# A change to a kernel

A Trainium2 kernel in raw Bass. Each change is traced through the code before it is run; then its result is given, and at the end why.

## The inputs

From the reference program:

~~~python
D_MODEL = 1024
BATCH = 1
SEQ = 512
DEPTH = 1
CHUNK = 64
MEM_LEN = 256
HEAD_DIM = 64
SB_HEADS = 8
SB_WIDTH = SB_HEADS * HEAD_DIM
POOL_WINDOWS = (2, 4, 8, 16)
POOL_GROUPS = 4
POOL_GROUP_DIM = 64
POOL_WIDTH = POOL_GROUPS * POOL_GROUP_DIM
X_HEADS = 4
X_WIDTH = X_HEADS * HEAD_DIM
N_BRANCH = 3
IN_COLS = 3 * SB_WIDTH + POOL_WIDTH + X_WIDTH + N_BRANCH * D_MODEL
Q_BLOCK = 128
N_GROUPS = 4
EXPERTS_PER_GROUP = 4
N_EXPERTS = N_GROUPS * EXPERTS_PER_GROUP
TOP_K = 2
EXPERT_FF = 512
EPS = 1e-6
kernel_name = "stickbreak_pool_memxattn_hiermoe_trunk"
_drawn_inputs = setup_inputs
def setup_inputs(seed: int = 0) -> dict:
    key = jax.random.key(seed)
    ks = jax.random.split(key, 24)
    f = jnp.float32
    L, D = DEPTH, D_MODEL
    def nrm(k, shape, fan_in):
        return jax.random.normal(k, shape, f) * (fan_in ** -0.5)
    def gain(k, shape):
        return 1.0 + 0.02 * jax.random.normal(k, shape, f)
    return {
        "x": jax.random.normal(ks[0], (BATCH, SEQ, D), f),
        "mem": jax.random.normal(ks[1], (BATCH, MEM_LEN, D), f),
        "norm_mix": gain(ks[2], (L, D)),
        "norm_mem": gain(ks[3], (L, D)),
        "w_in": nrm(ks[4], (L, D, IN_COLS), D),
        "w_pool": nrm(ks[5], (L, POOL_GROUPS, POOL_GROUP_DIM, POOL_GROUP_DIM), POOL_GROUP_DIM),
        "pool_scale": gain(ks[6], (L, POOL_WIDTH)),
        "w_kv_mem": nrm(ks[7], (L, D, 2 * X_WIDTH), D),
        "w_up_sb": nrm(ks[8], (L, SB_WIDTH, D), SB_WIDTH),
        "w_up_pool": nrm(ks[9], (L, POOL_WIDTH, D), POOL_WIDTH),
        "w_up_x": nrm(ks[10], (L, X_WIDTH, D), X_WIDTH),
        "w_out": nrm(ks[11], (L, D, D), D),
        "norm_ffn": gain(ks[12], (L, D)),
        "w_group": nrm(ks[13], (L, D, N_GROUPS), D),
        "b_group": 0.01 * jax.random.normal(ks[14], (L, N_GROUPS), f),
        "w_router": nrm(ks[15], (L, D, N_EXPERTS), D),
        "b_router": 0.01 * jax.random.normal(ks[16], (L, N_EXPERTS), f),
        "w_gate": nrm(ks[17], (L, N_EXPERTS, D, EXPERT_FF), D),
        "w_up": nrm(ks[18], (L, N_EXPERTS, D, EXPERT_FF), D),
        "w_down": nrm(ks[19], (L, N_EXPERTS, EXPERT_FF, D), EXPERT_FF),
        "norm_final": gain(ks[20], (D,)),
    }
def setup_inputs(seed=0):
    import zlib
    import numpy as np
    out = dict(_drawn_inputs(seed))
    spreads = {}
    factors = {'norm_mix': 2.848,
     'norm_mem': 8.0,
     'pool_scale': 11.289,
     'b_group': 35.248,
     'b_router': 52.688,
     'norm_final': 8.689,
     'norm_ffn': 8.0}
    for name, (base, spread) in spreads.items():
        noise = np.random.default_rng([zlib.crc32(name.encode()), seed]).standard_normal(out[name].shape)
        drawn = base * np.exp(spread * noise) if base else spread * noise
        out[name] = __import__('jax').numpy.asarray(drawn.astype(out[name].dtype))
    for name, factor in factors.items():
        out[name] = (out[name] * factor).astype(out[name].dtype)
    return out
~~~

## The kernel

This version passes the check below. Parts that the changes do not touch are left out, as marked.

~~~python
from contextlib import ExitStack
import concourse.bass as bass
from concourse import mybir
F32 = mybir.dt.float32
F32R = mybir.dt.float32r
BF16 = mybir.dt.bfloat16
I32 = mybir.dt.int32
U32 = mybir.dt.uint32
ALU = mybir.AluOpType
ACT = mybir.ActivationFunctionType
AX_X = mybir.AxisListType.X
P = 128
EPS = 1e-6
BIG = 1e30
NEG = -float(2 ** 100)
D = 1024
S = 512
MEM = 256
DH = 64
HEADS = 8
XHEADS = 4
SBW = 512
PW = 256
XW = 256
NG, EPG, NE, FF = 4, 4, 16, 512
KD = D // P
TB = S // P
MB = MEM // P
COL_K, COL_V, COL_U, COL_QX, COL_G = 512, 1024, 1536, 1792, 2048
SCALE = DH ** -0.5
OVER = (2 * S - 1) // P
TILES = NE + OVER
SLOT_TILES = TILES + 1
NO_ROW = 4 * S
CW = 2048
SPLIT = 3
RAW = 3
RAW_MOE = 12
RAW_OVER = 6
IN_FLIGHT = 4
FULL = 64
C_KM, C_VM, C_QX, C_U, C_V, C_PAIR = 0, 1, 2, 3, 4, 6
C_MERGE = C_PAIR + HEADS // 2
PER_DP = 6
C_OUT = C_MERGE + PER_DP * (KD // 2)
C_MOE = C_OUT + 4
PER_E = 6
C_OVER = C_MOE + PER_E * NE
assert PER_DP % SPLIT == 0 and PER_E % SPLIT == 0 and RAW_MOE == 2 * PER_E and NE % 2 == 0
ZOFF = {0: 0, 1: 512, 3: 896, 2: 1024}
ZN = {sb: S - P * sb for sb in range(TB)}
ZW = 1280
def stage_map(base):
    at = {}
    o = base
    for name, size in (("const", 9216), ("ring_hi", 4 * CW * SPLIT), ("ring_lo", 4 * CW * SPLIT),
                       ("raw", 4 * CW * RAW), ("m", 98304), ("t", 30720)):
        at[name] = o
        o += size
    at["end"] = o
    return at
def build_trunk(nc, x, mem, norm_mix, norm_mem, w_in, w_pool, pool_scale, w_kv_mem, w_up_sb,
# ... lines 63 to 68 left out
    def sb(name, shape, dt, region, offset=None):
        size = 1
        for n in shape[1:]:
            size *= n
        size *= 2 if dt == BF16 else 4
        if offset is None:
            offset = cursor.get(region, 0)
            cursor[region] = offset + (size + 31) // 32 * 32
        return nc.alloc_sbuf_tensor_at(name, shape, dt, offset=at[region] + offset)
    KB = 1024
    ident = sb("ident", [P, P], F32, "const")
    identb = sb("identb", [P, P], BF16, "const")
    negmask = sb("negmask", [P, P], BF16, "const")
    tri_f = sb("tri_f", [P, P], F32, "const")
    negtri = sb("negtri", [P, P], F32R, "const")
    negones = sb("negones", [P, P], F32R, "const")
    rank_tri = sb("rank_tri", [P, P], BF16, "const")
    ones_b = sb("ones_b", [P, P], BF16, "const")
    gain_rows = sb("gain_rows", [2 * KD + 2, P], F32, "const")
    gains = sb("gains", [P, 2 * KD + 2], F32, "const")
    wr = sb("wr", [P, KD, NG + NE], F32, "const")
    bias_bc = sb("bias_bc", [P, NG + NE], F32, "const")
    pos = sb("pos", [P, 16], F32, "const")
    inv_n = sb("inv_n", [P, 2, 16], F32, "const")
    wp = sb("wp", [P, 2, P], F32, "const")
    ss = sb("ss", [P, 16], F32, "const")
    rstd = sb("rstd", [P, 16], F32, "const")
# ... lines 96 to 109 left out
    before = sb("before", [P, NE, NE], F32, "const")
# ... lines 111 to 117 left out
    x_col = [sb(f"x_col{b}", [P, 1], I32, "const") for b in range(2)]
    y_col = [sb(f"y_col{b}", [P, 1], I32, "const") for b in range(2)]
    lgs = sb("lgs", [P, TB, NG + NE], F32, "const")
    ex = sb("ex", [P, TB, 8], F32, "const")
    sm = [sb(f"sm{i}", [P, TB], F32, "const") for i in range(8)]
    assert cursor["const"] <= at["ring_hi"] - at["const"], cursor
    ring_hi = sb("ring_hi", [P, SPLIT, CW], F32R, "ring_hi", 0)
    ring_lo = sb("ring_lo", [P, SPLIT, CW], F32R, "ring_lo", 0)
# ... lines 126 to 167 left out
    sig = sb("sig", [P, 3, 2, S], F32, "t", 0)
    merged = sb("merged", [P, 2, S], F32, "t", 12 * KB)
    branch = sb("branch", [P, 2, S], F32, "t", 16 * KB)
    gffn_bc = sb("gffn_bc", [P, D], F32, "t", 24 * KB)
    x2 = sb("x2", [P, TB, D], F32, "m", 0)
    h2 = sb("h2", [P, TB, D], F32, "m", 16 * KB)
    h2T = sb("h2T", [P, TB, KD, P], F32, "t", 0)
    rt = [sb(f"rt{i}", [P, TB, NE], F32, "t", 16 * KB + 256 * i) for i in range(16)]
    onehot_b = sb("onehot_b", [P, TB, NE], BF16, "t", 20 * KB)
    cmp_t = sb("cmp_t", [P, OVER, NE], F32, "t", 21 * KB)
    picked = sb("picked", [P, 2, TB, NE], F32, "t", 22 * KB)
    picked_slot = sb("picked_slot", [P, 2, TB, NE], F32, "t", 22 * KB + 512)
    at_part = sb("at_part", [P, 2 * TB, P], BF16, "m", 48 * KB)
# ... lines 181 to 203 left out
    ps = nc.alloc_psum_tensor("ps", [P, 8 * 512], F32)
    def bank(b, n=1):
        return ps[:, 512 * b:512 * (b + n)]
    h2_rows = nc.dram_tensor("h2_rows", [S, D], F32, kind="Internal").ap()
    y_rows = nc.dram_tensor("y_rows", [2 * S, D], F32, kind="Internal").ap()
    ctx = ExitStack()
    with ctx:
        sems = {}
        def sem(name):
            sems[name] = ctx.enter_context(nc.semaphore(name))
            return sems[name]
        consts_ready = sem("consts_ready")
        consts_mem = sem("consts_mem")
        gain_in = sem("gain_in")
# ... lines 218 to 220 left out
        small_in = sem("small_in")
# ... lines 222 to 231 left out
        gains_ps = sem("gains_ps")
        gains_ready = sem("gains_ready")
# ... lines 234 to 277 left out
        x2_half = sem("x2_half")
        x2_ready = sem("x2_ready")
        o_ps = sem("o_ps")
        gffn_in = sem("gffn_in")
        gfin_in = sem("gfin_in")
        h2_ready = sem("h2_ready")
        h2T_ps = sem("h2T_ps")
        h2T_a = sem("h2T_a")
        h2T_v = sem("h2T_v")
        lg_ps = sem("lg_ps")
        r_max = sem("r_max")
        r_exp = sem("r_exp")
        onehot_ready = sem("onehot_ready")
        rank_ps = sem("rank_ps")
        route_ready = sem("route_ready")
# ... lines 293 to 300 left out
        xe_in = [sem("xe_in0"), sem("xe_in1")]
# ... lines 302 to 318 left out
        def raw_slot(c):
            c0 = c[0]
            if c0 < C_MOE:
                return raw_a[:, c0 % RAW, :], raw_full[c0 % RAW]
            s = (c0 - C_MOE) % RAW_MOE if c0 < C_OVER else (c0 - C_OVER) % RAW_OVER
            return raw_moe[s], raw_full[s]
        def raw_count(c):
            c0, i, per = c
            if c0 < C_MOE:
                n, ring = c0 // RAW + 1, RAW
            else:
                m = c0 - C_MOE if c0 < C_OVER else c0 - C_OVER
                ring = RAW_MOE if c0 < C_OVER else RAW_OVER
                s = m % ring
                n = (len(range(s, C_MOE, RAW)) if s < RAW else 0) + m // ring + 1
                if c0 >= C_OVER:
                    n += (C_OVER - C_MOE) // RAW_MOE
            return FULL * n if i is None else FULL * n + i * (FULL * (per // ring))
        def upto(c, less=0):
            c0, i, per = c
            n = c0 + 1 - less
            return n if i is None else n + i * per
        def split_hi(act, c, width=CW):
            buf, full = raw_slot(c)
            act.wait_ge(full, raw_count(c))
            if c[0] >= SPLIT or c[1] is not None:
                act.wait_ge(chunk_used, upto(c, SPLIT))
            act.activation(ring_hi[:, c[0] % SPLIT, 0:width], buf[:, 0:width], ACT.Copy).then_inc(hi_ready, 1)
        def split_lo(dve, c, width=CW):
            buf, _ = raw_slot(c)
            s = c[0] % SPLIT
            dve.wait_ge(hi_ready, upto(c))
            dve.tensor_tensor(ring_lo[:, s, 0:width], buf[:, 0:width],
                              ring_hi[:, s, 0:width].bitcast(F32), ALU.subtract).then_inc(lo_ready, 1)
        def K(c0, i=None, per=0):
            return (c0, i, per)
        def after(eng, c):
            eng.wait_ge(chunk_used, upto(c))
        def width_of(c0):
            if C_MERGE <= c0 < C_OUT:
                return (CW, CW, CW, CW // 2, CW // 4, CW // 4)[(c0 - C_MERGE) % PER_DP]
            return CW
        def three(pe, out_ap, l_hi, l_lo, r_hi, r_lo, start, stop):
            pe.matmul(out_ap, l_hi, r_hi, start=start, stop=False, skip_group_check=True)
            pe.matmul(out_ap, l_hi, r_lo, start=False, stop=False, skip_group_check=True)
            return pe.matmul(out_ap, l_lo, r_hi, start=False, stop=stop, skip_group_check=True)
        @block.sync
        def _(sp):
            sp.dma_start(gain_rows[0:KD, :], norm_mix[0].rearrange("(k p) -> k p", p=P)).then_inc(gain_in, 16)
            sp.dma_start(gain_rows[KD:2 * KD, :], norm_mem[0].rearrange("(k p) -> k p", p=P)).then_inc(gain_in, 16)
            sp.dma_start(gain_rows[2 * KD:2 * KD + 2, :], pool_scale[0].rearrange("(k p) -> k p", p=P)).then_inc(gain_in, 16)
            sp.dma_start(memn[:, :, :], mem[0].rearrange("(b p) d -> p b d", p=P)).then_inc(mem_in, 16)
            def load(c, pieces):
                buf, full = raw_slot(c)
                for (a, b, shape), src in pieces:
                    dst = buf[:, a:b].rearrange("p (k n) -> p k n", k=shape)
                    sp.dma_start(dst, src).then_inc(full, FULL // len(pieces))
            def rows(w, k0, k1, c0, c1):
                return w[k0 * P:k1 * P, c0:c1].rearrange("(k p) n -> p k n", p=P)
            win = w_in[0]
# ... lines 379 to 406 left out
            for i in range(4):
                half, kh = divmod(i, 2)
                sp.wait_ge(lo_ready, C_OUT + i - RAW + 1)
                load(K(C_OUT + i), [((0, CW, 4), rows(w_out[0], 4 * kh, 4 * kh + 4, half * 512, half * 512 + 512))])
            def expert_in(c, i, e):
                k0 = 2 * i * P
                load(c, [((0, CW // 2, 2), w_gate[0, e, k0:k0 + 2 * P, :].rearrange("(k p) n -> p k n", p=P)),
                         ((CW // 2, CW, 2), w_up[0, e, k0:k0 + 2 * P, :].rearrange("(k p) n -> p k n", p=P))])
            def expert_out(c, i, e):
                k0 = 2 * i * P
                load(c, [((0, CW, 2), w_down[0, e, k0:k0 + 2 * P, :].rearrange("(k p) n -> p k n", p=P))])
            def in_flight(c):
                c = K(c[0] - IN_FLIGHT, c[1], c[2])
                sp.sem_inc(sp_free, 1)
                sp.wait_ge(raw_slot(c)[1], raw_count(c))
                sp.sem_inc(sp_free, 1)
# ... lines 423 to 426 left out
                else:
                    after(sp, K(C_OUT - 1))
                expert_in(K(C_MOE + i), i, 0)
            for i in range(4):
                if i == 3:
                    sp.wait_ge(h2_out, 16 * TB)
                    sp.wait_ge(h2T_ps, TB)
                expert_in(K(C_MOE + 4 + i), i, 1)
            expert_out(K(C_MOE + 8), 0, 0)
            sp.wait_ge(lg_ps, 1)
            expert_out(K(C_MOE + 9), 1, 0)
            with sp.Fori(0, NE // 2 - 1) as j:
                for n in range(2):
                    e = sp.snap(j * 2 + n)
                    for i in range(4):
                        c = K(C_MOE + 10 + PER_E * n + i, j, RAW_MOE)
                        sp.wait_ge(lo_ready, upto(c, RAW_MOE))
                        in_flight(c)
                        if n == 0 and i == 1:
                            sp.wait_ge(route_ready, 1)
                        expert_in(c, i, e + 2)
                    for i in range(2):
                        c = K(C_MOE + 14 + PER_E * n + i, j, RAW_MOE)
                        sp.wait_ge(lo_ready, upto(c, RAW_MOE))
                        in_flight(c)
                        expert_out(c, i, e + 1)
            for i in range(2):
# ... lines 454 to 469 left out
            for t in range(TB):
                sp.wait_ge(res_ready, t + 1)
                sp.dma_start(out[0, t * P:(t + 1) * P, :], x2[:, t, :]).then_inc(out_done, 16)
            sp.wait_ge(out_done, 16 * TB)
        @block.gpsimd
        def _(pool):
            n_step = [0]
            def step(ins):
                n_step[0] += 1
                ins.then_inc(consts_mem, 1)
                pool.wait_ge(consts_mem, n_step[0])
# ... lines 481 to 509 left out
            for g in range(4):
                lo = DH * (g % 2)
                pool.dma_start(wp[lo:lo + DH, g // 2, lo:lo + DH], w_pool[0, g]).then_inc(small_in, 16)
            pool.dma_start(wr[:, :, 0:NG], w_group[0].rearrange("(k p) n -> p k n", p=P)).then_inc(small_in, 16)
            pool.dma_start(wr[:, :, NG:NG + NE], w_router[0].rearrange("(k p) n -> p k n", p=P)).then_inc(small_in, 16)
            pool.dma_start(bias_bc[:, 0:NG], b_group[0:1, :].broadcast_to([P, NG])).then_inc(small_in, 16)
            pool.dma_start(bias_bc[:, NG:NG + NE], b_router[0:1, :].broadcast_to([P, NE])).then_inc(small_in, 16)
            pool.wait_ge(b_used, 3)
            pool.dma_start(gffn_bc[:, :], norm_ffn[0:1, :].broadcast_to([P, D])).then_inc(gffn_in, 16)
            after(pool, K(C_OUT - 1))
            pool.dma_start(x2[:, :, :], x[0].rearrange("(t p) d -> p t d", p=P)).then_inc(xres_in, 16)
            for t in range(TB):
                pool.wait_ge(h2_ready, t + 1)
                pool.dma_start(h2_rows[t * P:(t + 1) * P, :], h2[:, t, :]).then_inc(h2_out, 16)
            after(pool, K(C_OUT + 3))
            for b in range(2):
# ... lines 526 to 529 left out
            def x_load(tile, b, n):
                if n is not None:
                    pool.wait_ge(xe_ps, n)
                    pool.sem_inc(pool_free, 1)
                pool.tensor_copy(x_col[b][:, :], x_row[:, bass.ds(tile, 1)]).then_inc(x_col_set, 1)
                pool.wait_ge(x_col_set, tile + 1)
                pool.sem_inc(pool_free, 1)
                pool.indirect_dma_start(xe[b][:, :], None, h2_rows[:, :],
                                        bass.IndirectOffsetOnAxis(x_col[b][:, :].bitcast(U32), 0),
                                        bounds_check=S - 1, oob_is_err=False).then_inc(xe_in[b], 16)
            def y_store(tile, b, before):
                pool.wait_ge(y_a, tile + 1)
                pool.wait_ge(y_v, tile + 1)
                pool.sem_inc(pool_free, 1)
                pool.tensor_copy(y_col[b][:, :], y_row[:, bass.ds(tile, 1)]).then_inc(y_col_set, 1)
                pool.wait_ge(y_col_set, tile + 1)
                pool.sem_inc(pool_free, 1)
                pool.indirect_dma_start(y_rows[:, :], bass.IndirectOffsetOnAxis(y_col[b][:, :].bitcast(U32), 0),
                                        ye[b][:, :], None, bounds_check=2 * S - 1, oob_is_err=False).then_inc(y_out[b], 16)
                if before is not None:
                    pool.wait_ge(y_out[1 - b], 16 * before)
                    pool.sem_inc(ye_free, 1)
# ... lines 552 to 579 left out
        def _(act):
            def root(cols, n):
                act.wait_ge(ss_ready, n)
                act.activation(std[:, cols], ss[:, cols], ACT.Sqrt, scale=1.0 / D, bias=eps_c[:, :]) \
                   .then_inc(std_ready, cols.stop - cols.start)
# ... lines 585 to 611 left out
            def proj_hi(n, ahead, dst, src):
                if ahead is not None:
                    split_hi(act, K(ahead))
                if dst is not None:
                    after(act, K((C_KM, C_VM, C_QX, C_U, C_V + 1)[n - 1]))
                    act.activation(dst, src, ACT.Copy).then_inc(proj_h, 1)
# ... lines 618 to 621 left out
            def qk_hi(n, b):
                if n % 2:
                    after(act, K(C_PAIR + n // 2))
                else:
                    act.wait_ge(q_ps, n // 2 + 1)
                dst = (k_hi if n % 2 else q_hi)[:, n // 2 % 2, :]
                act.activation(dst, bank(b), ACT.Copy, scale=1.0 if n % 2 else SCALE).then_inc(qk_h, 1)
            def cross_exp(r):
                act.wait_ge(xs_max, r + 1)
                if r == 0:
                    act.wait_ge(pool_d, 2)
                else:
                    act.wait_ge(xt_ps, r)
                for i in range(8):
                    ins = act.activation(probs[:, i, :], bank(4, 4)[:, i * MEM:(i + 1) * MEM], ACT.Exp,
                                         bias=nmx[:, r, i:i + 1], scale=SCALE, accum_out=den[:, r, i:i + 1])
                ins.then_inc(xs_exp, 1)
            def cross_t(r):
                act.wait_ge(xt_ps, r + 1)
                if r > 0:
                    act.wait_ge(xo_ps, r)
                act.activation(pT_hi[:, :, :], bank(4, 4), ACT.Copy).then_inc(xt_h, 1)
            def cross_o(r):
                act.wait_ge(xo_ps, r + 1)
                for h in range(2):
                    rows = slice(DH * h, DH * h + DH)
                    ins = act.activation(xaT_hi[rows, r, :], bank(6 * r + h)[rows, :], ACT.Copy)
                ins.then_inc(xo_h, 1)
# ... lines 650 to 654 left out
            for c in range(2):
                act.activation(plT_hi[:, c, :], bank(c), ACT.Copy,
                               scale=gains[:, 2 * KD + c:2 * KD + c + 1]).then_inc(pool_h, 1)
            cross_t(0)
            qk_hi(0, 2)
# ... lines 660 to 667 left out
            def scores(n):
                return bank(3 * (n % 2), 3)[:, 0:ZW]
            def logarithm(n):
                act.wait_ge(z_ps, n + 1)
                if n > 0:
                    act.wait_ge(z_soft, n)
                act.activation(log_in[:, :], scores(n), ACT.Abs).then_inc(act_c, 1)
                act.wait_ge(act_c, 2 * n + 1)
                act.activation(log_in[:, :], log_in[:, :], ACT.Exp, scale=-1.0).then_inc(act_c, 1)
                act.wait_ge(act_c, 2 * n + 2)
                act.activation(log_in[:, :], log_in[:, :], ACT.Ln, bias=1.0).then_inc(z_ln, 1)
# ... lines 679 to 681 left out
            for n in range(HEADS + 2):
                if n >= 2:
                    m = n - 2
                    rows = slice(DH * (m % 2), DH * (m % 2) + DH)
                    act.wait_ge(av_ps, m + 1)
                    act.activation(sbT_hi[rows, m // 2, :], bank(7)[rows, :], ACT.Copy).then_inc(av_h, 1)
                if n < HEADS:
                    act.wait_ge(z_soft, n + 1)
                    act.activation(soft_hi[:, :], soft[:, :], ACT.Copy).then_inc(soft_h, 1)
                if n + 1 < HEADS:
                    logarithm(n + 1)
# ... lines 693 to 702 left out
            with act.Fori(0, KD // 2) as dp:
# ... lines 704 to 708 left out
                act.wait_ge(mg_ready, dp + 1)
                act.activation(mgT_hi[:, bass.ds(dp * 2, 2), :], merged[:, :, :], ACT.Copy).then_inc(mg_h, 1)
            act.preload_act_table_set("sqrt_and_others")
            for i in range(3):
                split_hi(act, K(C_OUT + i + 2))
            for t in range(TB + 1):
                if t < TB:
                    act.wait_ge(x2_ready, t + 1)
                    act.wait_ge(ss_ready, MB + TB + t)
                    act.activation(junk2[:, :], x2[:, t, :], ACT.Square, accum_out=ss[:, 8 + t:9 + t]).then_inc(ss_ready, 1)
                    root(slice(8 + t, 9 + t), MB + TB + t + 1)
                if t >= 1:
                    act.wait_ge(h2T_ps, t)
                    act.activation(h2T[:, t - 1, 0:4, :], bank(2 * ((t - 1) % 2)), ACT.Copy).then_inc(h2T_a, 1)
            split_hi(act, K(C_MOE + 1))
            split_hi(act, K(C_MOE + 2))
            act.wait_ge(r_max, 1)
            act.activation(ex[:, :, 0:5], ex[:, :, 0:5], ACT.Exp).then_inc(r_exp, 1)
            act.preload_act_table_set("silu_and_others")
            def xe_hi(n):
                act.wait_ge(xe_ps, n)
                act.activation(xT_hi[:, :], bank(2, 2), ACT.Copy).then_inc(xe_h, 1)
            def silu(c):
                after(act, c)
                act.activation(silu_g[:, :], bank(0), ACT.Silu).then_inc(silu_ready, 1)
            def aT_h(n):
                act.wait_ge(at_ps, n)
                act.activation(aT_hi[:, :], bank(4), ACT.Copy).then_inc(at_h, 1)
            def y_half(c, b, free):
                after(act, c)
                act.wait_ge(ye_free, free)
                act.activation(ye[b][:, 0:512], bank(5), ACT.Copy).then_inc(y_a, 1)
            xe_hi(1)
            for i in range(4):
# ... lines 743 to 780 left out
            for t in range(TB):
                act.wait_ge(comb_ready, t + 1)
                act.wait_ge(ss_ready, MB + 2 * TB + t)
                act.activation(junk3[:, :], x2[:, t, :], ACT.Square, accum_out=ss[:, 12 + t:13 + t]).then_inc(ss_ready, 1)
                root(slice(12 + t, 13 + t), MB + 2 * TB + t + 1)
        @block.tensor
        def _(pe):
            def chunk(c):
                pe.wait_ge(lo_ready, upto(c))
                s = c[0] % SPLIT
                return ring_hi[:, s, :], ring_lo[:, s, :]
            pe.wait_ge(consts_ready, 1)
            pe.wait_ge(gain_in, 48)
            pe.transpose(bank(7)[:, 0:2 * KD + 2], gain_rows[:, :], ident[0:2 * KD + 2, 0:2 * KD + 2]).then_inc(gains_ps, 1)
            for b in range(4):
                if b == 0:
                    pe.wait_ge(xn_ready, MB)
                for k in (2 * b, 2 * b + 1):
                    for m in range(MB):
                        o = (k % 2) * MEM + m * P
                        ins = pe.transpose(bank(b)[:, o:o + P], memn[:, m, k * P:(k + 1) * P], ident[:, :])
                ins.then_inc(memT_ps, 1)
            pe.wait_ge(xn_ready, MB + TB)
            pe.wait_ge(gains_ready, 1)
            for k in range(KD):
                if k >= 4:
# ... lines 807 to 825 left out
            def proj(b, wh, wl, o0, step):
                for k in range(KD):
                    o = o0 + k * step
                    ins = three(pe, bank(b), wh[:, o:o + P], wl[:, o:o + P], hT_hi[:, k, :], hT_lo[:, k, :],
                                k == 0, k == KD - 1)
                return ins
# ... lines 832 to 852 left out
            def cross_transpose(r):
                pe.wait_ge(xs_norm, r + 1)
                for h in range(2):
                    for m in range(MB):
                        for t in range(TB):
                            ins = pe.transpose(bank(4 + 2 * h + m)[:, t * P:(t + 1) * P],
                                               probs[:, h * TB + t, m * P:(m + 1) * P], ident[:, :])
                ins.then_inc(xt_ps, 1)
            def cross_out(r):
                pe.wait_ge(xt_l, r + 1)
                if r == 0:
                    pe.wait_ge(pool_l, 2)
                for h in range(2):
                    for m in range(MB):
                        ins = three(pe, bank(6 * r + h), vm_hi[:, m, r * P:(r + 1) * P], vm_lo[:, m, r * P:(r + 1) * P],
                                    pT_hi[:, 2 * h + m, :], pT_lo[:, 2 * h + m, :], m == 0, m == MB - 1)
                ins.then_inc(xo_ps, 1)
            def project_qk(n, b):
                wh, wl = chunk(K(C_PAIR + n // 2))
                if n >= 4:
                    pe.wait_ge(z_ps, n - 2)
                proj(b, wh, wl, 1024 * (n % 2), P).then_inc(chunk_used if n % 2 else q_ps, 1)
            cross_scores(0)
            for kh in range(2):
# ... lines 877 to 934 left out
            def values(m):
                pr = m // 2
                pe.wait_ge(a_l, m + 1)
                if m >= 1:
                    pe.wait_ge(av_l, m)
                for sbk in range(TB):
                    o, w = ZOFF[sbk], ZN[sbk]
                    ins = three(pe, bank(7)[:, sbk * P:], v_hi[:, sbk, pr * P:(pr + 1) * P],
                                v_lo[:, sbk, pr * P:(pr + 1) * P], attn_hi[:, o:o + w], attn_lo[m % 2][:, o:o + w],
                                sbk == 0, sbk == TB - 1)
                ins.then_inc(av_ps, 1)
# ... lines 946 to 950 left out
            def gate(g, d, dp):
                wh, wl = chunk(K(C_MERGE + PER_DP * d + g, dp, PER_DP))
                proj(2 * g, wh, wl, 0, 256)
                proj(2 * g + 1, wh, wl, P, 256).then_inc(chunk_used, 1)
# ... lines 955 to 999 left out
                        ins = three(pe, bank(t), mgT_hi[:, k, t * P:(t + 1) * P],
                                    mgT_lo[:, k, t * P:(t + 1) * P], wh[:, kk * 512:(kk + 1) * 512],
                                    wl[:, kk * 512:(kk + 1) * 512], k == 0, k == KD - 1)
                ins.then_inc(chunk_used, 1)
            out_w = [chunk(K(C_OUT + 2 + kh)) for kh in range(2)]
            pe.wait_ge(b_used, 3 + 3 * (KD // 2))
            def out_block(t):
                for k in range(KD):
                    wh, wl = out_w[k // 4]
                    n0 = (k % 4) * 512
                    ins = three(pe, bank(4 + t), mgT_hi[:, k, t * P:(t + 1) * P], mgT_lo[:, k, t * P:(t + 1) * P],
                                wh[:, n0:n0 + 512], wl[:, n0:n0 + 512], k == 0, k == KD - 1)
                    if t == TB - 1 and k % 4 == 3:
                        ins.then_inc(chunk_used, 1)
                if t < TB - 1:
                    ins.then_inc(o_ps, 1)
            def h2_transpose(t):
                pe.wait_ge(h2_ready, t + 1)
                if t == 0:
                    pe.wait_ge(x2_half, 1)
                if t >= 2:
                    pe.wait_ge(h2T_a, t - 1)
                    pe.wait_ge(h2T_v, t - 1)
                for k in range(KD):
                    ins = pe.transpose(bank(2 * (t % 2), 2)[:, k * P:(k + 1) * P], h2[:, t, k * P:(k + 1) * P], ident[:, :])
                ins.then_inc(h2T_ps, 1)
            def logits(t):
                if t == 0:
                    pe.wait_ge(x2_ready, 1)
                    pe.wait_ge(small_in, 16 * 8)
                pe.wait_ge(h2T_a, t + 1)
                pe.wait_ge(h2T_v, t + 1)
                for k in range(KD):
                    ins = pe.matmul(bank(4)[:, t * (NG + NE):(t + 1) * (NG + NE)], h2T[:, t, k, :],
                                    wr[:, k, :], start=k == 0, stop=k == KD - 1)
                if t == TB - 1:
                    ins.then_inc(lg_ps, 1)
            out_block(0)
            out_block(1)
            out_block(2)
            h2_transpose(0)
            out_block(3)
            h2_transpose(1)
            logits(0)
            h2_transpose(2)
            logits(1)
            h2_transpose(3)
            logits(2)
            logits(3)
            pe.wait_ge(onehot_ready, 1)
            for t in range(TB):
                for u in range(t + 1):
                    pe.matmul(bank(5)[:, t * NE:(t + 1) * NE], (rank_tri if u == t else ones_b)[:, :],
                              onehot_b[:, u, :], start=u == 0, stop=u == t)
            for u in range(TB):
# ... lines 1055 to 1064 left out
            def x_transpose(n, b, loads, read):
                pe.wait_ge(xe_in[b], loads * 16)
                if read is not None:
                    pe.wait_ge(xe_l, read)
                for k in range(KD):
                    ins = pe.transpose(bank(2, 2)[:, k * P:(k + 1) * P], xe[b][:, k * P:(k + 1) * P], ident[:, :])
                ins.then_inc(xe_ps, 1)
# ... lines 1072 to 1084 left out
            def a_transpose(n, read):
                pe.wait_ge(act_ready, n)
                if read is not None:
                    pe.wait_ge(at_l, read)
                for f in range(4):
                    ins = pe.transpose(bank(4)[:, f * P:(f + 1) * P], act_e[:, f * P:(f + 1) * P], ident[:, :])
                ins.then_inc(at_ps, 1)
# ... lines 1092 to 1137 left out
        def _(dve):
            n_link = [0]
            def link(ins):
                n_link[0] += 1
                ins.then_inc(dve_c, 1)
                dve.wait_ge(dve_c, n_link[0])
            def rsqrt(cols, n):
                dve.wait_ge(ss_ready, n)
                link(dve.tensor_scalar(ms[:, cols], ss[:, cols], 1.0 / D, EPS, ALU.mult, ALU.add))
                dve.wait_ge(std_ready, n)
                link(dve.reciprocal(rstd[:, cols], std[:, cols]))
                link(dve.tensor_tensor(ms[:, cols], ms[:, cols], rstd[:, cols], ALU.mult))
                link(dve.tensor_tensor(ms[:, cols], ms[:, cols], rstd[:, cols], ALU.mult))
                link(dve.tensor_scalar(ms[:, cols], ms[:, cols], -0.5, 1.5, ALU.mult, ALU.add))
                link(dve.tensor_tensor(rstd[:, cols], rstd[:, cols], ms[:, cols], ALU.mult))
            rsqrt(slice(0, MB), MB)
            for b in range(MB):
                dve.tensor_scalar(memn[:, b, :], memn[:, b, :], rstd[:, b:b + 1], None, ALU.mult).then_inc(xn_ready, 1)
            split_lo(dve, K(0))
            dve.wait_ge(gains_ps, 1)
            dve.tensor_copy(gains[:, :], bank(7)[:, 0:2 * KD + 2]).then_inc(gains_ready, 1)
            rsqrt(slice(MB, MB + TB), MB + TB)
            for t in range(TB):
                dve.tensor_scalar(xn[:, t, :], xn[:, t, :], rstd[:, MB + t:MB + t + 1], None, ALU.mult).then_inc(xn_ready, 1)
            split_lo(dve, K(1))
            dve.wait_ge(gains_ready, 1)
            for b in range(4):
                dve.wait_ge(memT_h, 2 * b + 2)
# ... lines 1166 to 1173 left out
            def less(dst, src, hi):
                return dve.tensor_tensor(dst, src, hi.bitcast(F32), ALU.subtract)
            def flat(ap):
                return ap.rearrange("p a b -> p (a b)")
# ... lines 1178 to 1193 left out
            def window(dst, src, rows, c, shift):
                link(dve.tensor_tensor(dst[rows, c, U0:], src[rows, c, U0:], src[rows, c, U0 - shift:U0 + S - shift], ALU.add))
# ... lines 1196 to 1213 left out
            def qk_lo(n, b):
                dve.wait_ge(qk_h, n + 1)
                hi, lo = (k_hi, k_lo) if n % 2 else (q_hi, q_lo)
                dve.scalar_tensor_tensor(lo[:, n // 2 % 2, :], bank(b), 1.0 if n % 2 else SCALE,
                                         hi[:, n // 2 % 2, :].bitcast(F32), ALU.mult, ALU.subtract).then_inc(qk_l, 1)
            def cross_max(r):
                dve.wait_ge(xs_ps, r + 1)
                link(dve.tensor_reduce(nmx[:, r, :], bank(4, 4).rearrange("p (i m) -> p i m", m=MEM), AX_X, ALU.max))
                dve.tensor_scalar(nmx[:, r, :], nmx[:, r, :], -SCALE, None, ALU.mult).then_inc(xs_max, 1)
            def cross_norm(r):
                dve.wait_ge(xs_exp, r + 1)
                link(dve.reciprocal(rden[:, r, :], den[:, r, :]))
                for i in range(8):
                    ins = dve.tensor_scalar(probs[:, i, :], probs[:, i, :], rden[:, r, i:i + 1], None, ALU.mult)
                ins.then_inc(xs_norm, 1)
            def cross_t(r):
                dve.wait_ge(xt_h, r + 1)
                less(flat(pT_lo[:, :, :]), bank(4, 4), flat(pT_hi[:, :, :])).then_inc(xt_l, 1)
            def cross_o(r):
                dve.wait_ge(xo_h, r + 1)
                for h in range(2):
                    rows = slice(DH * h, DH * h + DH)
                    ins = less(xaT_lo[rows, r, :], bank(6 * r + h)[rows, :], xaT_hi[rows, r, :])
                ins.then_inc(xo_l, 1)
# ... lines 1238 to 1260 left out
            for n in range(HEADS + 2):
                if n < HEADS:
# ... lines 1263 to 1265 left out
                    dve.scalar_tensor_tensor(soft[:, :], bank(3 * (n % 2), 3)[:, 0:ZW], 0.0, log_in[:, :],
                                             ALU.max, ALU.add).then_inc(z_soft, 1)
                if n >= 2:
                    m = n - 2
# ... lines 1270 to 1291 left out
            with dve.Fori(0, KD // 2) as dp:
                for i in range(PER_DP):
                    split_lo(dve, K(C_MERGE + i + 2, dp, PER_DP), width_of(C_MERGE + (i + 2) % PER_DP))
                    if i >= 3:
# ... lines 1296 to 1303 left out
                        if j > 0:
                            dve.tensor_tensor(merged[:, :, :], merged[:, :, :], branch[:, :, :], ALU.add) \
                               .then_inc(b_add if j == 1 else mg_ready, 1)
                dve.wait_ge(mg_h, dp + 1)
                dve.tensor_tensor(mgT_lo[:, bass.ds(dp * 2, 2), :], merged[:, :, :],
# ... lines 1309 to 1313 left out
            link(dve.tensor_scalar(base_c[:, :], e128[:, :], -1.0, float((NE - 1) * P), ALU.mult, ALU.add))
            dve.wait_ge(xres_in, 16)
            after(dve, K(C_OUT + 1))
            dve.tensor_tensor(x2[:, :, 0:512], bank(0, 4).rearrange("p (t n) -> p t n", t=TB),
                              x2[:, :, 0:512], ALU.add).then_inc(x2_half, 1)
            split_lo(dve, K(C_MOE))
            dve.wait_ge(gffn_in, 16)
            dve.wait_ge(x2_half, 1)
            for t in range(TB + 1):
                if t < TB:
                    if t < TB - 1:
                        dve.wait_ge(o_ps, t + 1)
                    else:
                        after(dve, K(C_OUT + 3))
                    dve.tensor_tensor(x2[:, t, 512:1024], bank(4 + t), x2[:, t, 512:1024], ALU.add).then_inc(x2_ready, 1)
                if t >= 1:
                    dve.wait_ge(h2T_ps, t)
                    dve.tensor_copy(h2T[:, t - 1, 4:8, :], bank(2 * ((t - 1) % 2) + 1)).then_inc(h2T_v, 1)
                if t < TB:
                    rsqrt(slice(8 + t, 9 + t), MB + TB + t + 1)
                    dve.scalar_tensor_tensor(h2[:, t, :], x2[:, t, :], rstd[:, 8 + t:9 + t], gffn_bc[:, :],
                                             ALU.mult, ALU.mult).then_inc(h2_ready, 1)
            dve.wait_ge(lg_ps, 1)
            lgw = NG + NE
            for t in range(TB):
                ins = dve.tensor_tensor(lgs[:, t, :], bank(4)[:, t * lgw:(t + 1) * lgw], bias_bc[:, :], ALU.add)
                link(ins)
            gl, el = lgs[:, :, 0:NG], lgs[:, :, NG:lgw]
            def row(v, n):
                return v[:, :].unsqueeze(2).broadcast_to([P, TB, n])
            def each(v, n):
                return v[:, 0:n].unsqueeze(1).broadcast_to([P, TB, n])
            def first_max(dst, vals, mx, lowest, tmp, n):
                link(dve.tensor_reduce(mx[:, :], vals, AX_X, ALU.max))
                link(dve.tensor_tensor(tmp, vals, row(mx, n), ALU.is_equal))
                link(dve.tensor_tensor(tmp, tmp, each(jm, n), ALU.mult))
                link(dve.tensor_reduce(lowest[:, :], tmp, AX_X, ALU.min))
                link(dve.tensor_tensor(dst, each(jm, n), row(lowest, n), ALU.is_equal))
# ... lines 1352 to 1361 left out
            first_max(m2, elm, v2, lowest, tmp, NE)
            dve.tensor_tensor(onehot_b[:, :, :], m1, m2, ALU.add).then_inc(onehot_ready, 1)
            link(dve.tensor_tensor(ex[:, :, 0:NG], gl, row(gmax, NG), ALU.subtract))
            dve.tensor_tensor(ex[:, :, 4:5], v2[:, :].unsqueeze(2), v1[:, :].unsqueeze(2), ALU.subtract).then_inc(r_max, 1)
            rank = bank(5)[:, 0:TB * NE].rearrange("p (t e) -> p t e", t=TB)
            n_tok = bank(5)[:, TB * NE:(TB + 1) * NE]
# ... lines 1368 to 1394 left out
            for r in range(2):
                cs = slice(r * TB, (r + 1) * TB)
                dve.tensor_tensor(at_part[:, cs, :], slot_no[:, :].unsqueeze(1).broadcast_to([P, TB, P]),
                                  part_i[:, cs].unsqueeze(2).broadcast_to([P, TB, P]), ALU.is_equal).then_inc(sel_ready, 1)
            dve.wait_ge(rows_ps, 1)
            link(dve.tensor_scalar(y_row[:, :], bank(6)[:, 0:SLOT_TILES], float(NO_ROW), None, ALU.add))
# ... lines 1401 to 1418 left out
            def xe_lo(n):
                dve.wait_ge(xe_h, n)
                dve.tensor_tensor(xT_lo[:, :], bank(2, 2), xT_hi[:, :].bitcast(F32), ALU.subtract).then_inc(xe_l, 1)
            def gated(n):
                dve.wait_ge(silu_ready, n)
                dve.tensor_tensor(act_e[:, :], bank(1), silu_g[:, :], ALU.mult).then_inc(act_ready, 1)
            def aT_l(n):
                dve.wait_ge(at_h, n)
                dve.tensor_tensor(aT_lo[:, :], bank(4), aT_hi[:, :].bitcast(F32), ALU.subtract).then_inc(at_l, 1)
            def y_half(c, b, free):
                after(dve, c)
                dve.wait_ge(ye_free, free)
                dve.tensor_copy(ye[b][:, 512:1024], bank(6)).then_inc(y_v, 1)
# ... lines 1432 to 1481 left out
_INS = ["x", "mem", "norm_mix", "norm_mem", "w_in", "w_pool", "pool_scale", "w_kv_mem", "w_up_sb", "w_up_pool",
        "w_up_x", "w_out", "norm_ffn", "w_group", "b_group", "w_router", "b_router", "w_gate", "w_up", "w_down",
        "norm_final"]
def kernel(**inputs):
# ... lines 1486 to 1490 left out
    for name in _INS:
        a = np.ascontiguousarray(inputs[name])
        arrays[f"in_{name}"] = a
        args.append(nc.dram_tensor(f"in_{name}", a.shape, mybir.dt.from_np(a.dtype), kind="ExternalInput").ap())
    args.append(nc.dram_tensor("out_0", (1, S, D), F32, kind="ExternalOutput").ap())
# ... lines 1496 to 1499 left out
~~~

## The check

Each version is built for the chip and then run in the instruction-level simulator with its race detector on. The run must end, and the outputs must be finite and agree with the reference within bounds. A version can fail by a data race, a semaphore race, a deadlock, NaN or inf, wrong values, a read of memory that it has not written, or a refusal by the build. The simulator fills memory that was never written with NaN and refuses most reads of bytes that still belong to an earlier tile. The race detector takes semaphore waits and drains, with what follows from them, as order. Queue order serves between TensorE's matmuls and transposes, except in the row-tile case below; on another engine it does not order a compute instruction's write after an earlier compute instruction's read, whatever the distance. It also counts as data races, when nothing orders them, two engines on one PSUM bank and 32-partition quadrant, reads included; two matmuls from different row tiles of one tiling mode into one bank and quadrant; and two Pool instructions in which different Q7 cores both read or both write the same 16 partitions, the cores being counted from each operand's start partition. A wait on an engine's compute instruction covers its earlier compute instructions. Most reads of SBUF or PSUM bytes last written under another tensor's name are refused, padding included.

## Change 1, to the kernel above

~~~diff
--- before.py
+++ after.py
@@ -53,7 +53,7 @@
 def stage_map(base):
     at = {}
     o = base
-    for name, size in (("const", 9216), ("ring_hi", 4 * CW * SPLIT), ("ring_lo", 4 * CW * SPLIT),
+    for name, size in (("const", 9280), ("ring_hi", 4 * CW * SPLIT), ("ring_lo", 4 * CW * SPLIT),
                        ("raw", 4 * CW * RAW), ("m", 98304), ("t", 30720)):
         at[name] = o
         o += size
@@ -84,8 +84,8 @@
     negones = sb("negones", [P, P], F32R, "const")
     rank_tri = sb("rank_tri", [P, P], BF16, "const")
     ones_b = sb("ones_b", [P, P], BF16, "const")
-    gain_rows = sb("gain_rows", [2 * KD + 2, P], F32, "const")
-    gains = sb("gains", [P, 2 * KD + 2], F32, "const")
+    gain_rows = sb("gain_rows", [3 * KD + 2, P], F32, "const")
+    gains = sb("gains", [P, 3 * KD + 2], F32, "const")
     wr = sb("wr", [P, KD, NG + NE], F32, "const")
     bias_bc = sb("bias_bc", [P, NG + NE], F32, "const")
     pos = sb("pos", [P, 16], F32, "const")
@@ -171,7 +171,7 @@
     gffn_bc = sb("gffn_bc", [P, D], F32, "t", 24 * KB)
     x2 = sb("x2", [P, TB, D], F32, "m", 0)
     h2 = sb("h2", [P, TB, D], F32, "m", 16 * KB)
-    h2T = sb("h2T", [P, TB, KD, P], F32, "t", 0)
+    x2T = sb("x2T", [P, TB, KD, P], F32, "t", 0)
     rt = [sb(f"rt{i}", [P, TB, NE], F32, "t", 16 * KB + 256 * i) for i in range(16)]
     onehot_b = sb("onehot_b", [P, TB, NE], BF16, "t", 20 * KB)
     cmp_t = sb("cmp_t", [P, OVER, NE], F32, "t", 21 * KB)
@@ -281,9 +281,10 @@
         gffn_in = sem("gffn_in")
         gfin_in = sem("gfin_in")
         h2_ready = sem("h2_ready")
-        h2T_ps = sem("h2T_ps")
-        h2T_a = sem("h2T_a")
-        h2T_v = sem("h2T_v")
+        x2T_ps = sem("x2T_ps")
+        x2T_a = sem("x2T_a")
+        x2T_v = sem("x2T_v")
+        wrg_ready = sem("wrg_ready")
         lg_ps = sem("lg_ps")
         r_max = sem("r_max")
         r_exp = sem("r_exp")
@@ -367,6 +368,7 @@
             sp.dma_start(gain_rows[0:KD, :], norm_mix[0].rearrange("(k p) -> k p", p=P)).then_inc(gain_in, 16)
             sp.dma_start(gain_rows[KD:2 * KD, :], norm_mem[0].rearrange("(k p) -> k p", p=P)).then_inc(gain_in, 16)
             sp.dma_start(gain_rows[2 * KD:2 * KD + 2, :], pool_scale[0].rearrange("(k p) -> k p", p=P)).then_inc(gain_in, 16)
+            sp.dma_start(gain_rows[2 * KD + 2:3 * KD + 2, :], norm_ffn[0].rearrange("(k p) -> k p", p=P)).then_inc(gain_in, 16)
             sp.dma_start(memn[:, :, :], mem[0].rearrange("(b p) d -> p b d", p=P)).then_inc(mem_in, 16)
             def load(c, pieces):
                 buf, full = raw_slot(c)
@@ -430,10 +432,9 @@
             for i in range(4):
                 if i == 3:
                     sp.wait_ge(h2_out, 16 * TB)
-                    sp.wait_ge(h2T_ps, TB)
                 expert_in(K(C_MOE + 4 + i), i, 1)
             expert_out(K(C_MOE + 8), 0, 0)
-            sp.wait_ge(lg_ps, 1)
+            sp.wait_ge(lg_ps, TB)
             expert_out(K(C_MOE + 9), 1, 0)
             with sp.Fori(0, NE // 2 - 1) as j:
                 for n in range(2):
@@ -444,6 +445,7 @@
                         in_flight(c)
                         if n == 0 and i == 1:
                             sp.wait_ge(route_ready, 1)
+                            sp.wait_ge(xe_in[0], 16)
                         expert_in(c, i, e + 2)
                     for i in range(2):
                         c = K(C_MOE + 14 + PER_E * n + i, j, RAW_MOE)
@@ -718,8 +720,8 @@
                     act.activation(junk2[:, :], x2[:, t, :], ACT.Square, accum_out=ss[:, 8 + t:9 + t]).then_inc(ss_ready, 1)
                     root(slice(8 + t, 9 + t), MB + TB + t + 1)
                 if t >= 1:
-                    act.wait_ge(h2T_ps, t)
-                    act.activation(h2T[:, t - 1, 0:4, :], bank(2 * ((t - 1) % 2)), ACT.Copy).then_inc(h2T_a, 1)
+                    act.wait_ge(x2T_ps, t)
+                    act.activation(x2T[:, t - 1, 0:4, :], bank(2 * ((t - 1) % 2)), ACT.Copy).then_inc(x2T_a, 1)
             split_hi(act, K(C_MOE + 1))
             split_hi(act, K(C_MOE + 2))
             act.wait_ge(r_max, 1)
@@ -790,8 +792,8 @@
                 s = c[0] % SPLIT
                 return ring_hi[:, s, :], ring_lo[:, s, :]
             pe.wait_ge(consts_ready, 1)
-            pe.wait_ge(gain_in, 48)
-            pe.transpose(bank(7)[:, 0:2 * KD + 2], gain_rows[:, :], ident[0:2 * KD + 2, 0:2 * KD + 2]).then_inc(gains_ps, 1)
+            pe.wait_ge(gain_in, 64)
+            pe.transpose(bank(7)[:, 0:3 * KD + 2], gain_rows[:, :], ident[0:3 * KD + 2, 0:3 * KD + 2]).then_inc(gains_ps, 1)
             for b in range(4):
                 if b == 0:
                     pe.wait_ge(xn_ready, MB)
@@ -1003,8 +1005,8 @@
                 ins.then_inc(chunk_used, 1)
             out_w = [chunk(K(C_OUT + 2 + kh)) for kh in range(2)]
             pe.wait_ge(b_used, 3 + 3 * (KD // 2))
-            def out_block(t):
-                for k in range(KD):
+            def out_block(t, k0=0, k1=KD):
+                for k in range(k0, k1):
                     wh, wl = out_w[k // 4]
                     n0 = (k % 4) * 512
                     ins = three(pe, bank(4 + t), mgT_hi[:, k, t * P:(t + 1) * P], mgT_lo[:, k, t * P:(t + 1) * P],
@@ -1013,38 +1015,37 @@
                         ins.then_inc(chunk_used, 1)
                 if t < TB - 1:
                     ins.then_inc(o_ps, 1)
-            def h2_transpose(t):
-                pe.wait_ge(h2_ready, t + 1)
+            def x2_transpose(t):
+                pe.wait_ge(x2_ready, t + 1)
                 if t == 0:
                     pe.wait_ge(x2_half, 1)
                 if t >= 2:
-                    pe.wait_ge(h2T_a, t - 1)
-                    pe.wait_ge(h2T_v, t - 1)
+                    pe.wait_ge(x2T_a, t - 1)
+                    pe.wait_ge(x2T_v, t - 1)
                 for k in range(KD):
-                    ins = pe.transpose(bank(2 * (t % 2), 2)[:, k * P:(k + 1) * P], h2[:, t, k * P:(k + 1) * P], ident[:, :])
-                ins.then_inc(h2T_ps, 1)
+                    ins = pe.transpose(bank(2 * (t % 2), 2)[:, k * P:(k + 1) * P], x2[:, t, k * P:(k + 1) * P], ident[:, :])
+                ins.then_inc(x2T_ps, 1)
             def logits(t):
                 if t == 0:
-                    pe.wait_ge(x2_ready, 1)
-                    pe.wait_ge(small_in, 16 * 8)
-                pe.wait_ge(h2T_a, t + 1)
-                pe.wait_ge(h2T_v, t + 1)
+                    pe.wait_ge(wrg_ready, 1)
+                pe.wait_ge(x2T_a, t + 1)
+                pe.wait_ge(x2T_v, t + 1)
                 for k in range(KD):
-                    ins = pe.matmul(bank(4)[:, t * (NG + NE):(t + 1) * (NG + NE)], h2T[:, t, k, :],
+                    ins = pe.matmul(bank(4 + t)[:, 0:NG + NE], x2T[:, t, k, :],
                                     wr[:, k, :], start=k == 0, stop=k == KD - 1)
-                if t == TB - 1:
-                    ins.then_inc(lg_ps, 1)
+                ins.then_inc(lg_ps, 1)
             out_block(0)
             out_block(1)
+            x2_transpose(0)
             out_block(2)
-            h2_transpose(0)
-            out_block(3)
-            h2_transpose(1)
+            x2_transpose(1)
             logits(0)
-            h2_transpose(2)
+            out_block(3, 0, 4)
+            x2_transpose(2)
             logits(1)
-            h2_transpose(3)
+            out_block(3, 4, KD)
             logits(2)
+            x2_transpose(3)
             logits(3)
             pe.wait_ge(onehot_ready, 1)
             for t in range(TB):
@@ -1155,7 +1156,7 @@
                 dve.tensor_scalar(memn[:, b, :], memn[:, b, :], rstd[:, b:b + 1], None, ALU.mult).then_inc(xn_ready, 1)
             split_lo(dve, K(0))
             dve.wait_ge(gains_ps, 1)
-            dve.tensor_copy(gains[:, :], bank(7)[:, 0:2 * KD + 2]).then_inc(gains_ready, 1)
+            dve.tensor_copy(gains[:, :], bank(7)[:, 0:3 * KD + 2]).then_inc(gains_ready, 1)
             rsqrt(slice(MB, MB + TB), MB + TB)
             for t in range(TB):
                 dve.tensor_scalar(xn[:, t, :], xn[:, t, :], rstd[:, MB + t:MB + t + 1], None, ALU.mult).then_inc(xn_ready, 1)
@@ -1317,27 +1318,47 @@
             dve.tensor_tensor(x2[:, :, 0:512], bank(0, 4).rearrange("p (t n) -> p t n", t=TB),
                               x2[:, :, 0:512], ALU.add).then_inc(x2_half, 1)
             split_lo(dve, K(C_MOE))
+            dve.wait_ge(small_in, 16 * 8)
+            dve.tensor_tensor(wr[:, :, :], wr[:, :, :],
+                              gains[:, 2 * KD + 2:3 * KD + 2].unsqueeze(2).broadcast_to([P, KD, NG + NE]),
+                              ALU.mult).then_inc(wrg_ready, 1)
             dve.wait_ge(gffn_in, 16)
             dve.wait_ge(x2_half, 1)
-            for t in range(TB + 1):
-                if t < TB:
-                    if t < TB - 1:
-                        dve.wait_ge(o_ps, t + 1)
-                    else:
-                        after(dve, K(C_OUT + 3))
-                    dve.tensor_tensor(x2[:, t, 512:1024], bank(4 + t), x2[:, t, 512:1024], ALU.add).then_inc(x2_ready, 1)
-                if t >= 1:
-                    dve.wait_ge(h2T_ps, t)
-                    dve.tensor_copy(h2T[:, t - 1, 4:8, :], bank(2 * ((t - 1) % 2) + 1)).then_inc(h2T_v, 1)
-                if t < TB:
-                    rsqrt(slice(8 + t, 9 + t), MB + TB + t + 1)
-                    dve.scalar_tensor_tensor(h2[:, t, :], x2[:, t, :], rstd[:, 8 + t:9 + t], gffn_bc[:, :],
-                                             ALU.mult, ALU.mult).then_inc(h2_ready, 1)
-            dve.wait_ge(lg_ps, 1)
             lgw = NG + NE
+            def x2_half_b(t):
+                if t < TB - 1:
+                    dve.wait_ge(o_ps, t + 1)
+                else:
+                    after(dve, K(C_OUT + 3))
+                dve.tensor_tensor(x2[:, t, 512:1024], bank(4 + t), x2[:, t, 512:1024], ALU.add).then_inc(x2_ready, 1)
+            def x2T_half_b(t):
+                dve.wait_ge(x2T_ps, t + 1)
+                dve.tensor_copy(x2T[:, t, 4:8, :], bank(2 * (t % 2) + 1)).then_inc(x2T_v, 1)
+            def normed(t):
+                rsqrt(slice(8 + t, 9 + t), MB + TB + t + 1)
+                dve.scalar_tensor_tensor(h2[:, t, :], x2[:, t, :], rstd[:, 8 + t:9 + t], gffn_bc[:, :],
+                                         ALU.mult, ALU.mult).then_inc(h2_ready, 1)
+            def logit(t):
+                dve.wait_ge(lg_ps, t + 1)
+                return dve.scalar_tensor_tensor(lgs[:, t, :], bank(4 + t)[:, 0:lgw], rstd[:, 8 + t:9 + t],
+                                                bias_bc[:, :], ALU.mult, ALU.add)
+            x2_half_b(0)
+            normed(0)
+            x2_half_b(1)
+            x2T_half_b(0)
+            normed(1)
+            x2_half_b(2)
+            x2T_half_b(1)
+            normed(2)
+            x2T_half_b(2)
+            x2_half_b(3)
+            rsqrt(slice(8 + 3, 9 + 3), MB + TB + 3 + 1)
+            x2T_half_b(3)
+            dve.scalar_tensor_tensor(h2[:, 3, :], x2[:, 3, :], rstd[:, 11:12], gffn_bc[:, :],
+                                     ALU.mult, ALU.mult).then_inc(h2_ready, 1)
             for t in range(TB):
-                ins = dve.tensor_tensor(lgs[:, t, :], bank(4)[:, t * lgw:(t + 1) * lgw], bias_bc[:, :], ALU.add)
-                link(ins)
+                ins = logit(t)
+            link(ins)
             gl, el = lgs[:, :, 0:NG], lgs[:, :, NG:lgw]
             def row(v, n):
                 return v[:, :].unsqueeze(2).broadcast_to([P, TB, n])
~~~

### Trace

**1. Hunks.**
- `const` region 9216 → 9280; later regions move up 64 B.
- `gain_rows` [26,128], `gains` [128,26].
- `h2T` renamed `x2T` ("t", 0).
- Semaphores renamed `x2T_*`; new `wrg_ready`.
- SP: fourth gain DMA, rows 18:26, `gain_in` +16.
- SP: `h2T_ps` wait dropped; `lg_ps` wait 1 → 4.
- SP loop: new `xe_in[0] >= 16`.
- ACT: renames only; the loop order stays.
- PE: `gain_in` 64, transpose of 26 rows into bank 7.
- PE: `out_block` takes a k range; transposes read `x2`; logits go to `bank(4+t)[:, 0:20]`, `lg_ps` +1 per t; new order.
- DVE: `gains` copy of 26 columns.
- DVE: `wr *= gains[:,18:26]`; reordered tail; logits scaled by `rstd`.

**2. Space and gains.** `gain_rows` stays 512 B per partition. `gains` goes from 72 B (rounded to 96) to 104 B (128): +32 against +64 of room, so the assert holds. The six sizes add to 9280 + 3·24576 + 98304 + 30720 = 212032 B. The base is left out, so the end cannot be formed. Four DMAs give 64 = the PE wait. The transpose count of 26 is even and fp32. DVE's earlier `dve.wait_ge(gains_ready, 1)` orders the new read of `gains`.

**3. `wr`.** Eight Pool DMAs give `small_in` 128 = `16 * 8`, now waited on DVE before the in-place multiply. PE reads `wr` after `wrg_ready >= 1`, which also carries the dropped `small_in` wait. Both SBUF inputs start at partition 0. `bias_bc` is covered by the same wait. The maths: (x2·rstd·g)@wr = rstd·(x2@(g·wr)), with tokens on partitions in both `bank(4+t)` and `rstd[:, 8+t]`. Equal up to rounding.

**4. Counts of the split block.** `out_block(3,0,4)` increments `chunk_used` at k=3, `out_block(3,4,8)` at k=7. `after(dve, K(C_OUT+3))` needs both. `o_ps` reaches 3. The group in bank 7 stays open across `x2_transpose(2)` (banks 0,1) and `logits(1)` (bank 5). The Trainium skill, "PSUM — Partial Sum Buffer", limits what a first matmul clears to the bank holding its output, so bank 7's partial sum survives.

**5. Is there a wait cycle?** Write O, T, L for PE's out_block, transpose, logits; X, N, C for DVE's `x2_half_b`, `normed`, `x2T_half_b`; S, R, A for ACT's square, root, copy.
- PE: O0 O1 T0 O2 T1 L0 O3a T2 L1 O3b L2 T3 L3.
- DVE: X0 N0 X1 C0 N1 X2 C1 N2 C2 X3 rsqrt3 C3 h2_3.
- ACT, loop over t: S0 R0, S1 R1 A0, S2 R2 A1, S3 R3 A2, A3.

Run by hand:
- O0, O1 give `o_ps` 2. X0 → `x2_ready` 1. S0, R0, N0 run. T0 runs (`x2_ready` 1, `x2_half` 1) → `x2T_ps` 1.
- O2 → `o_ps` 3. X1, C0 (`x2T_v` 1). S1, R1, A0 (`x2T_a` 1). N1. T1 → `x2T_ps` 2.
- L0 needs a, v ≥ 1 and `wrg_ready`: met. `lg_ps` 1. O3a runs.
- X2 → `x2_ready` 3. C1 (`x2T_v` 2). S2, R2, A1 (`x2T_a` 2). N2.
- T2 needs `x2_ready` 3 and a, v ≥ 1: met, `x2T_ps` 3. L1 needs a, v ≥ 2: met. O3b runs.
- C2 → `x2T_v` 3. X3 needs `chunk_used` ≥ C_OUT+4, given by O3b, which precedes L2: `x2_ready` 4.
- S3, R3, then A2 (`x2T_ps >= 3`) → `x2T_a` 3. L2 needs a, v ≥ 3: met.
- T3 needs `x2_ready` 4, a, v ≥ 2 → `x2T_ps` 4. rsqrt3 needs `ss_ready` 10 and the root: done. C3, A3, L3 → `lg_ps` 4.

The tight point is A2 behind S3 behind O3b; O3b is issued before L2, so no cycle forms.

**6. PSUM banks 0–3.** T0 writes banks 0,1, T1 banks 2,3, last read by the `x2_half` add; T0 waits `x2_half >= 1` and T1 follows it in the queue. T2 rewrites 0,1 after A0, C0; T3 rewrites 2,3 after A1, C1. ACT reads the even bank and DVE the odd one.

**7. PSUM banks 4–7.** L_t writes bank 4+t, read by X_t. L_t waits `x2T_v >= t+1`; C_t follows X_t on DVE and a wait covers earlier instructions. `logit(t)` reads bank 4+t after `lg_ps >= t+1` while later logits go to other banks. The rank matmuls into bank 5 wait `onehot_ready`, an increment on a later DVE instruction than all four `logit` reads.

**8. `x2` reads.** T_t reads `x2[:, t, :]` after `x2_ready >= t+1`, and T0's `x2_half` wait. In N0, `rsqrt` waits `ss_ready`, which follows ACT's `x2_ready` wait, so X_t is complete before `h2` is computed. For t=3 the final `link` of rsqrt3 orders `rstd[:, 11]` before both `h2_3` and `logit(3)`; indices 8+3 = 11 agree. `lgs` slices are disjoint and `link(ins)` on the last covers all four.

**9. Who last used "t" 0–16 KiB before `x2T`?** `sig` (0–12 KiB) and `merged` (12–16 KiB). A0 and C0 wait `x2T_ps >= 1`, behind PE's out matmuls, `b_used` wait and X0, whose DVE completion covers the `mgT_lo` read of `merged`. ACT's own read of `merged` signals `mg_h`, waited on by DVE before X0. Every `x2T` slice is written under its name before L_t reads it.

**10. Dropped waits.** PE no longer waits on `h2_ready` and no longer reads `h2`. SP's `h2T_ps` wait protected `h2` from an expert load; the only remaining reader of `h2` is Pool's DMA, covered by `h2_out >= 64`. `lg_ps >= 4` marks the last read of `x2T`, as the old single increment did.

A side effect of the old chain: PE's wait on `h2_ready` put DVE's reads of `gffn_bc` (t 24–28 KiB) and writes of `h2` before `lg_ps`. Now SP has those through `h2_out >= 64`, waited earlier in its queue, since each Pool DMA waits `h2_ready`. PE and ACT regain them through `onehot_ready` and `r_max`, later DVE instructions than `h2_3`. `junk2` writes by S3 precede A3, hence L3 and `lg_ps` 4. The layout of `raw_moe` and `junk2` (lines 126–203) is left out.

**11. New SP wait.** `xe_in[0] >= 16` sits after `route_ready`. Its producer is `x_load` on Pool, needing `x_row` and `x_col_set`; the calls (552–579) are left out. On the printed lines the load depends on no expert chunk C_MOE+11, so it can arrive. Each increment is one DMA; the reload of buffer 0 waits `xe_ps`, which follows PE's wait on the first 16, so 16 is met by the first gather alone. Later trips pass at once.

**12. Weighing.** No cycle, no unordered bank use and no count mismatch shows in the printed lines. The riskiest new access is L2/L3 writing banks 6 and 7 after DVE's adds, closed by `pe.wait_ge(x2T_v, t + 1)`; the riskiest wait is L2 on A2, closed by `out_block(3, 4, KD)` standing before `logits(2)`. Remaining doubt lies in the unseen aliasing of `raw_moe`, the unseen base of the space map, and rounding near a routing tie. The forecast is a pass.

Verdict before the run: it passes the check (chance of passing: 77 in 100).

### Result

The version passed the check. It also gave the right result on a Trainium2 chip.

## Why change 1 passed

A near version failed with a data race:

~~~text
PsumBankConflict: PSUM bank conflict (core 0): PE WRITE(ps) and the earlier DVE READ(ps) both use PSUM bank 4, partitions 0-31, and nothing orders them: the earlier instruction is DVE instruction #249 and engine PE is only synchronized with DVE instructions through #245.
[cut]
~~~

From that version to this one:

~~~diff
--- before.py
+++ after.py
@@ -1032,5 +1032,5 @@
                 pe.wait_ge(x2T_v, t + 1)
                 for k in range(KD):
-                    ins = pe.matmul(bank(4)[:, t * (NG + NE):(t + 1) * (NG + NE)], x2T[:, t, k, :],
+                    ins = pe.matmul(bank(4 + t)[:, 0:NG + NE], x2T[:, t, k, :],
                                     wr[:, k, :], start=k == 0, stop=k == KD - 1)
                 ins.then_inc(lg_ps, 1)
@@ -1341,5 +1341,5 @@
             def logit(t):
                 dve.wait_ge(lg_ps, t + 1)
-                return dve.scalar_tensor_tensor(lgs[:, t, :], bank(4)[:, t * lgw:(t + 1) * lgw], rstd[:, 8 + t:9 + t],
+                return dve.scalar_tensor_tensor(lgs[:, t, :], bank(4 + t)[:, 0:lgw], rstd[:, 8 + t:9 + t],
                                                 bias_bc[:, :], ALU.mult, ALU.add)
             x2_half_b(0)
~~~

The fragile place is `logit(t)`. `lg_ps` now rises once per token block, so `dve.wait_ge(lg_ps, t + 1)` lets DVE read block t while PE may still be writing later blocks. This holds because each block has its own bank: PE writes `bank(4 + t)[:, 0:NG + NE]` and DVE reads `bank(4 + t)[:, 0:lgw]`. Each such write follows the residual add out of that bank through `pe.wait_ge(x2T_v, t + 1)`.

The near version kept all four blocks in `bank(4)`, in disjoint 20-column slices. `logits(3)` waits on DVE only up to `x2T_half_b(3)`; after it DVE runs the `h2[:, 3, :]` product, then `logit(0)` to `logit(2)`, unordered against that write. The message does not name the pair. The gap of four from #245 to #249 makes `x2T_half_b(3)` the likely #245 and `logit(2)` the likely #249.

The rule comes from the message, and the Trainium skill, "PSUM — Partial Sum Buffer", agrees: two engines on one bank and quadrant collide even at disjoint columns, with a hardware error and mostly wrong reads. The near version on a chip: not run.

The original kernel also packed everything into `bank(4)`. There `if t == TB - 1` gave a single increment, so `dve.wait_ge(lg_ps, 1)` came after all four blocks.

The trace in hindsight. Step 7 decided it: "`logit(t)` reads bank 4+t after `lg_ps >= t+1` while later logits go to other banks". Step 12 ranked PE's writes after DVE's adds as riskiest; the near version failed instead on the reads that step 7 covered.

The recounts agree: 212032 B, 96 to 128 B for `gains`, `small_in` 128, `ss_ready` 10.

Three steps rested on left-out lines: step 2 on the base of the space map, step 10 on the `raw_moe` layout and its guess at what the `h2T_ps` wait protected, step 11 on the `x_load` calls. The run settles space, aliasing and the `xe_in[0]` wait; routing ties only for these inputs.

To carry over. When one semaphore increment after a group of matmuls becomes one increment per block, check whether the reader of block t shares a PSUM bank with the writes of later blocks; disjoint columns within one bank and quadrant do not separate two engines.
